# A change to a kernel

A Trainium2 kernel in Tile. Each change is traced through the code before it is run; then its result is given, and at the end why.

## The inputs

From the reference program:

~~~python
D_MODEL = 1024
BATCH = 1
SEQ = 128
DEPTH = 2
DEC_BATCH = 1
DEC_SEQ = 1024
PAST_LEN = 256
GRID_W = 64
N_EVEN = (DEPTH + 1) // 2
N_ODD = DEPTH // 2
DA_HEADS = 4
DA_QK = 64
DA_V = 2 * DA_QK
DA_WIDTH = DA_HEADS * DA_V
S5_WIDTH = D_MODEL - DA_WIDTH
S5_CH = 16
S5_GROUPS = S5_WIDTH // S5_CH
S5_STATE = 64
IN_WIDTH = 3 * DA_WIDTH + S5_WIDTH
POOL_WINDOWS = (2, 4, 8, 16)
POOL_GROUPS = len(POOL_WINDOWS)
POOL_CH = D_MODEL // POOL_GROUPS
FF_HIDDEN = 4 * D_MODEL
N_MOD = 6
ROPE_BASE = 10000.0
Q_BLOCK = 128
EPS = 1e-6
kernel_name = 'hybrid_diffattn_s5_pool_diffusion_step'
~~~

The reference program's inputs, by name, type and shape:

~~~text
x_prompt: float32 [1, 128, 1024]
x_sample: float32 [1, 1024, 1024]
cache_k: float32 [1, 1, 256, 4, 128]
cache_v: float32 [1, 1, 256, 4, 128]
state_s5: float32 [1, 1, 2, 32, 64, 2]
c: float32 [1, 1024]
c_ctx: float32 [1024]
mod_w: float32 [2, 1024, 6144]
mod_b: float32 [2, 6144]
norm_g: float32 [2, 2, 1024]
mix_w_in: float32 [1, 1024, 2048]
mix_w_out: float32 [1, 1024, 1024]
diff_lambda_qk: float32 [1, 4, 64]
diff_subln_g: float32 [1, 128]
s5_lambda_re: float32 [1, 2, 32, 64]
s5_lambda_im: float32 [1, 2, 32, 64]
s5_log_dt: float32 [1, 2, 32]
s5_b_re: float32 [1, 2, 32, 64, 16]
s5_b_im: float32 [1, 2, 32, 64, 16]
s5_c_re: float32 [1, 2, 32, 16, 64]
s5_c_im: float32 [1, 2, 32, 16, 64]
s5_d: float32 [1, 512]
s5_w_glu: float32 [1, 512, 512]
pool_w: float32 [1, 4, 256, 256]
pool_scale: float32 [1, 1024]
ff_w1: float32 [2, 1024, 4096]
ff_w2: float32 [2, 4096, 1024]
final_norm_g: float32 [1024]
~~~

## The kernel

This version passes the check below. Parts that the changes do not touch are left out, as marked.

~~~python
import math
import numpy as np
import concourse.bass as bass
import concourse.tile as tile
from concourse import mybir
from concourse.masks import make_identity
F32 = mybir.dt.float32
F32R = mybir.dt.float32r
I32 = mybir.dt.int32
AF = mybir.ActivationFunctionType
ALU = mybir.AluOpType
AX = mybir.AxisListType
PSUM = bass.MemoryType.PSUM
DRAM = bass.MemoryType.DRAM
D = 1024
KT = 8
TL, TX = 1024, 128
NTOK = TL + TX
NB = 3
BN = 384
HEADS = 4
PAST = 256
KEYS = TL + PAST
G = 32
C8 = 8
NCL, NCX = TL // C8, TX // C8
UC = NCL + 1 + NCX
SLOTS = UC + 1
FF = 4096
NFF = FF // 128
EPS = 1e-6
RB = 3
LAM_INIT = 0.8 - 0.6 * math.exp(-0.3 * 0)
WINDOWS = (2, 4, 8, 16)
MAGIC = 12582912.0
SEGS = [[(0, BN, 0)], [(0, BN, 0)], [(0, 256, 0), (256, BN, 1)]]
def build(nc, tc, a, o, probe=None):
    V, A, T, P = nc.vector, nc.scalar, nc.tensor, nc.gpsimd
    dma = nc.sync.dma_start
    def pr(name, ap):
        if probe is not None:
            probe(nc, name, ap)
    class Pool:
        def __init__(self, name, side=None, space=None, waits="tile"):
            kw = dict(name=name, bufs=1)
            if waits is not None:
                kw["reuse_waits"] = waits
            if space is not None:
                kw["space"] = space
            if side is not None:
                kw["side"] = side
            self.cm = tc.tile_pool(**kw)
            self.p = self.cm.__enter__()
        def __call__(self, shape, dt, name, bufs=1, tag=None):
            return self.p.tile(shape, dt, name=name, tag=tag or name, bufs=bufs)
        def close(self):
            self.cm.__exit__(None, None, None)
    def tt(e, out, x, y, op):
        e.tensor_tensor(out, x, y, op=op)
    def stt(e, out, x, s, y, op0, op1):
        e.scalar_tensor_tensor(out, x, s, y, op0=op0, op1=op1)
    dr = Pool("dram", space=DRAM, waits=None)
    uS = dr([512, C8, UC], F32, "uS")
    yS = dr([G, 128, UC], F32, "yS")
# ... lines 65 to 69 left out
    cS = dr([KT, 128, NTOK], F32, "cS")
    K = Pool("consts", side="left")
    ident = K([128, 128], F32, "ident")
# ... lines 73 to 84 left out
    def part(n, pat=None, **kw):
        v = pack[:, off[0]:off[0] + n]
        off[0] += n
        return v.rearrange(pat, **kw) if pat else v
# ... lines 89 to 95 left out
    dskip = part(4)
# ... lines 97 to 105 left out
    W = Pool("W", side="left")
    WA = [Pool("WA", side="left")]
    WB = [2]
    GB = [3]
    YB = [1]
    H = Pool("H", side="left")
    psn = Pool("psn", side="left", space=PSUM)
    def bcast(ap, shape):
        return ap.to_broadcast(shape)
    def table_set(name):
        return nc.scalar.preload_act_table_set(name)
    table_set("silu_and_others")
    IT = Pool("inT", side="right")
    inT = IT([128, G, 2, 128], F32, "inT")
    S = Pool("s5p", side="right")
# ... lines 121 to 131 left out
        V.tensor_scalar(k, t, 1.4426950408889634, MAGIC, op0=ALU.mult, op1=ALU.add)
# ... lines 133 to 136 left out
        V.tensor_scalar(p, r, cf[7], None, op0=ALU.mult)
        for i in (6, 5, 4, 3, 2, 1):
            stt(V, p, p, cf[i], r, ALU.add, ALU.mult)
        V.tensor_scalar(p, p, 1.0, None, op0=ALU.add)
        V.tensor_scalar(k, k, 127.0 + 8388608.0, None, op0=ALU.add)
        V.tensor_scalar(k.bitcast(I32), k.bitcast(I32), 23, None, op0=ALU.logical_shift_left)
# ... lines 143 to 165 left out
    V.tensor_scalar(kk, kk, MAGIC, None, op0=ALU.add)
# ... lines 167 to 169 left out
    c1 = 6.28125
# ... lines 171 to 181 left out
    tt(V, pw[:, :, 1], trig, mag[:, None, :].to_broadcast([128, 2, G]), ALU.mult)
    def cmul(e, ore, oim, xr, xi, yr, yi, tmp, neg_im=False):
        tt(e, ore, xr, yr, ALU.mult)
        tt(e, tmp, xi, yi, ALU.mult)
        tt(e, ore, ore, tmp, ALU.subtract)
        tt(e, oim, xr, yi, ALU.mult)
        tt(e, tmp, xi, yr, ALU.mult)
        tt(e, oim, oim, tmp, ALU.add)
# ... lines 190 to 212 left out
    tt(V, fden[:, 2], am1, lim, ALU.mult)
    tt(V, ff[:, 1], ff[:, 1], fden[:, 2], ALU.subtract)
    tt(V, ff, ff, fden[:, 0:1].to_broadcast([128, 2, G]), ALU.mult)
    bb = S([128, 2, G + 1, 16], F32, "bb")
    V.memset(bb[:, :, G], 0.0)
    big = S([128, 512], F32, "in_t", bufs=2)
    bgv = big.rearrange("p (g h) -> p g h", g=G)
    fb = lambda j: ff[:, j, :, None].to_broadcast([128, G, 16])
    cmul(V, bb[:, 0, :G], bb[:, 1, :G], fb(0), fb(1), braw[:, 0], braw[:, 1], bgv)
    pin = S([128, 2, C8, G], F32, "pin")
    pout = S([128, 2, C8, G], F32, "pout")
    V.tensor_copy(pin[0:64], pw[0:64, :, 0:8][:, :, ::-1])
    V.tensor_copy(pin[64:128], pw[64:128, :, 0:8])
    V.tensor_copy(pout[0:64], pw[0:64, :, 1:9])
    V.tensor_copy(pout[64:128], pw[64:128, :, 1:9][:, :, ::-1])
    A.activation(csil[:, :, 0:2], cs, AF.Silu)
    V.memset(csil[:, :, 2:32], 0.0)
    def mod_chunk(layer, n):
        gp = lambda shape, nm: psn(shape, F32, nm, bufs=GB[0], tag="g") if psn is not None else pT([128, 512], F32, "tp", bufs=2)
        pm = gp([128, 512], "pm")
        for k2 in range(4):
            raw = W([128, 2, 512], F32, "raw", bufs=RB)
            dma(raw, a["mod_w"][layer, n, k2])
            for j in range(2):
                k = 2 * k2 + j
                g = k % 4
                T.matmul(pm[32 * g:32 * g + 32], csil[:, k], raw[:, j], start=k < 4, stop=k >= 4,
                         tile_position=(0, 32 * g))
        ms = K([128, 512], F32, "ms", bufs=1)
        A.activation(ms, pm, AF.Copy)
        p2 = gp([128, 4, 2], "p2")
        p2 = p2 if psn is not None else p2[:, 0:8].rearrange("p (a b) -> p a b", a=4)
        for j in range(4):
            T.matmul(p2[:, j], ms[:, 128 * j:128 * j + 128], sel2, start=True, stop=True)
        tt(V, modc[layer][:, 4 * n:4 * n + 4], p2, modb[:, layer, 4 * n:4 * n + 4, None].to_broadcast([128, 4, 2]),
           ALU.add)
    def scale_vec(i):
        layer, half = divmod(i, 2)
        s = modc[layer][:, (3 * half + 1) * 8:(3 * half + 2) * 8]
        stt(V, avec[i], s, 1.0, ng[:, i, :, None].to_broadcast([128, KT, 2]), ALU.add, ALU.mult)
    def norm_stats(xb, sc, tag, nb=2):
        ps = psn([128, BN], F32, "nps", bufs=GB[0], tag="g")
        for k in range(KT):
            sq = sc([128, BN], F32, tag[0], bufs=nb)
            A.activation(sq, xb[:, k], AF.Square)
            g = k % 4
            T.matmul(ps[32 * g:32 * g + 32], ones32, sq, start=k < 4, stop=k >= 4, tile_position=(0, 32 * g))
        s4 = sc([128, BN], F32, tag[1], bufs=nb)
        A.activation(s4, ps, AF.Copy)
        pb = psn([128, BN], F32, "npb", bufs=GB[0], tag="g")
        T.matmul(pb, selbc, s4, start=True, stop=True)
        y = sc([128, BN], F32, tag[2], bufs=YB[0])
        A.activation(y, pb, AF.Ln, bias=epsc)
        A.activation(y, y, AF.Exp, scale=-0.5)
        u = sc([128, BN], F32, tag[1], bufs=nb)
        tt(V, u, y, y, ALU.mult)
        stt(V, u, pb, epsc, u, ALU.add, ALU.mult)
        V.tensor_scalar(u, u, -0.5, 1.5, op0=ALU.mult, op1=ALU.add)
        tt(V, y, y, u, ALU.mult)
        return y
    def norm_apply(b, xb, y, i, shift, sc, tag, hi, lo, nb=2):
        for k in range(KT):
            t = sc([128, BN], F32, tag, bufs=nb)
            for s0, s1, r in SEGS[b]:
                stt(V, t[:, s0:s1], xb[:, k, s0:s1], avec[i][:, k, r:r + 1], y[:, s0:s1], ALU.mult, ALU.mult)
                A.activation(hi[:, k, s0:s1], t[:, s0:s1], AF.Identity, bias=shift[:, k, r:r + 1])
                stt(V, lo[:, k, s0:s1], t[:, s0:s1], shift[:, k, r:r + 1], hi[:, k, s0:s1], ALU.add, ALU.subtract)
    def weights(src, shape, scale=None, nm="w"):
        raw = W(shape, F32, "raw", bufs=RB)
        dma(raw, src)
        hi = WA[0](shape, F32R, nm + "h", bufs=WB[0])
        lo = WA[0](shape, F32R, nm + "l", bufs=WB[0])
        if scale is None:
            A.activation(hi, raw, AF.Copy)
            tt(V, lo, raw, hi, ALU.subtract)
        else:
            A.activation(hi, raw, AF.Copy, scale=scale)
            stt(V, lo, raw, scale, hi, ALU.mult, ALU.subtract)
        return hi, lo
    def mm3(p, w, x, nk, order=None):
        n = 0
        for k in order or range(nk):
            for wi, xi in ((0, 0), (0, 1), (1, 0)):
                T.matmul(p, w[wi][:, k], x[xi][:, k], start=n == 0, stop=n == 3 * nk - 1)
                n += 1
    hb, wu = [], []
    shift0 = modc[0][:, 0:8]
    for b in range(NB):
        xb = X0([128, KT, BN], F32, "x0", bufs=2)
        if b == 0:
            mod_chunk(0, 0)
        for k in range(0, KT, 4):
            dma(xb[:, k:k + 4], a["x"][b][:, k:k + 4])
        if b == 0:
            for n in range(1, 4):
                mod_chunk(0, n)
            scale_vec(0)
        if b < 2:
            wu.append(weights(a["w_in"][b], [128, KT, 128]))
        y = norm_stats(xb, X0, ("sq", "sq", "y"), 3)
        hi = H([128, KT, BN], F32R, f"hi{b}")
        lo = H([128, KT, BN], F32R, f"lo{b}")
# ... lines 315 to 317 left out
    def table(e, src, pwr, g0):
        xri = S([128, 2, 4, C8, 16], F32, "in_ri", bufs=2)
        xr, xi = xri[:, 0], xri[:, 1]
        tmp = S([128, 512], F32, "in_t", bufs=2).rearrange("p (g s h) -> p g s h", g=4, s=C8)
        sh = [128, 4, C8, 16]
        q = lambda j: pwr[:, j, :, g0:g0 + 4].rearrange("p s g -> p g s")[:, :, :, None].to_broadcast(sh)
        w = lambda j: src[j][:, g0:g0 + 4, None, :].to_broadcast(sh)
        return xr, xi, tmp, q, w, e
# ... lines 326 to 373 left out
    R = Pool("mix", side="left")
    UM = Pool("um", side="left")
    ST = R([128, 2, G, SLOTS], F32, "ST")
    U = [R([128, 8, UC], F32, f"U{i}") for i in range(4)]
# ... lines 378 to 396 left out
    for g0 in range(0, G, 3):
        n = min(3, G - g0)
        for ri in range(2):
# ... lines 400 to 406 left out
            A.activation(s[64:128, :, NCL + 2:UC + 1], p[64:128, :n, NCL + 1:UC][:, :, ::-1], AF.Copy)
            V.memset(s[64:128, :, NCL + 1:NCL + 2], 0.0)
    pin_.close()
    IT.close()
    RP = Pool("rope", side="right")
    SO = Pool("s5o", side="right")
    cos = RP([128, NTOK], F32, "cos")
    sin = RP([128, NTOK], F32, "sin")
    dma(cos, a["cos"])
    dma(sin, a["sin"])
    rp = lambda shape, dt, name: RP(shape, dt, name, bufs=7, tag="rp")
    def scan_step(j):
        sh = [128, 2, G]
        if j < NCX:
            cur = ST[:, :, :, j:j + NCL + 2:NCL + 1]
            nxt = ST[:, :, :, j + 1:j + NCL + 3:NCL + 1]
            sh = sh + [2]
            ar, ai = ar8[:, :, :, None].to_broadcast(sh), ai8[:, :, :, None].to_broadcast(sh)
        else:
            cur, nxt, ar, ai = ST[:, :, :, j], ST[:, :, :, j + 1], ar8, ai8
        t1 = RP(sh, F32, "sc1", bufs=2)
        t2 = RP(sh, F32, "sc2", bufs=2)
        tt(V, t1, cur, ar, ALU.mult)
        tt(V, t2, cur[:, ::-1], ai, ALU.mult)
        tt(V, t1, t1, t2, ALU.add)
        tt(V, nxt, nxt, t1, ALU.add)
    pvt = Pool("pvt", side="right", space=PSUM)
    py = Pool("py", side="right", space=PSUM)
    def proj_tile(h, kind):
        w = weights(a["w_in"][4 + 3 * h + kind], [128, KT, 128], scale=0.125 if kind == 0 else None)
        for b in range(NB):
            p = pmm([128, BN], F32, "pmm", bufs=4)
            mm3(p, w, hb[b], KT)
            if kind < 2:
                cb, sb = cos[:, b * BN:(b + 1) * BN], sin[:, b * BN:(b + 1) * BN]
                zs = rp([128, BN], F32, "zs")
                A.activation(zs[0:64], p[64:128], AF.Copy)
                A.activation(zs[64:128], p[0:64], AF.Copy)
                t = rp([128, BN], F32, "rt")
                tt(V, t, p, cb, ALU.mult)
                tt(P, zs, zs, sb, ALU.mult)
                tt(P, t, t, zs, ALU.add)
                hi = rp([128, BN], F32R, "rhi")
                lo = rp([128, BN], F32R, "rlo")
                A.activation(hi, t, AF.Copy)
                tt(V, lo, t, hi, ALU.subtract)
                for i, x in enumerate((hi.bitcast(F32), lo.bitcast(F32))):
                    if kind == 0:
                        dma(qS[h, i].rearrange("x m r c -> (x m r) c")[:, b * BN:(b + 1) * BN], x)
                        continue
                    kd = kS[h, i].rearrange("x m r c -> (x m r) c")
                    if b < 2:
                        dma(kd[:, b * BN:(b + 1) * BN], x)
                    else:
                        dma(kd[:, 768:1024], x[:, 0:256])
                        dma(kd[:, KEYS:KEYS + TX], x[:, 256:384])
                if kind == 1 and b == 2:
                    dma(o["nk"][h], t[:, 256:384])
# ... lines 465 to 484 left out
        raw = rp([128, PAST], F32, "craw")
        dma(raw, a[("", "cache_k", "cache_v")[kind]][h])
        hi = rp([128, PAST], F32R, "chi")
        lo = rp([128, PAST], F32R, "clo")
# ... lines 489 to 495 left out
    def s5_out(oc):
        g0 = 4 * oc
        orr = SO([128, 4, 128], F32, "orr", bufs=2)
        oii = SO([128, 4, 128], F32, "oii", bufs=2)
        mt = SO([128, 4, 128], F32, "mt", bufs=2)
        dma(orr, oS[0, g0:g0 + 4].rearrange("g p m -> p g m"))
        dma(oii, oS[1, g0:g0 + 4].rearrange("g p m -> p g m"))
        dma(mt, mS[g0:g0 + 4].rearrange("g s h x -> (s h) g x"))
        yb = SO([128, 4, UC], F32, "yb", bufs=1)
        for g2 in range(2):
            gg = g0 + 2 * g2
            E = SO([128, 2, 2, UC], F32, "E", bufs=2)
            V.tensor_copy(E[0:64], ST[0:64, :, gg:gg + 2, 0:UC])
            A.activation(E[64:128, :, :, 0:NCL], ST[64:128, :, gg:gg + 2, 0:NCL][:, :, :, ::-1], AF.Copy)
            A.activation(E[64:128, :, :, NCL + 1:UC], ST[64:128, :, gg:gg + 2, NCL + 1:UC][:, :, :, ::-1], AF.Copy)
            V.memset(E[64:128, :, :, NCL:NCL + 1], 0.0)
            p = py([128, 2, UC], F32, "py", bufs=2)
            for j in range(2):
                gi = 2 * g2 + j
                g = g0 + gi
                T.matmul(p[:, j], mt[:, gi], U[g // 8][:, g % 8], start=True, stop=False)
                T.matmul(p[:, j], orr[:, gi], E[:, 0, j], start=False, stop=False)
                T.matmul(p[:, j], oii[:, gi], E[:, 1, j], start=False, stop=True)
            A.activation(yb[:, 2 * g2:2 * g2 + 2], p, AF.Copy)
        dma(yS[g0:g0 + 4].rearrange("g p c -> p g c"), yb)
    step = 0
    for i in range(12):
        proj_tile(*divmod(i, 3))
        if i < 8:
            for _ in range(16):
                scan_step(step)
                step += 1
        if i == 7:
            sfin = RP([128, 2, G], F32, "sfin")
            V.tensor_copy(sfin, ST[:, :, :, UC])
            dma(o["ns"], sfin)
        if i >= 8:
            s5_out(2 * (i - 8))
            s5_out(2 * (i - 8) + 1)
    assert step == NCL
    py.close()
    pvt.close()
    pmm.close()
    SO.close()
    RP.close()
    R.close()
    H.close()
    WA[0].close()
    GP = Pool("glu", side="left")
    WA[0] = GP
    AT = Pool("att", side="right")
    pS = Pool("pS", side="left", space=PSUM)
    ofs = {}
    last_exp = [None]
    SP = [pS([128, KEYS], F32, f"SP{m}") for m in range(2)]
    pT = Pool("pT", side="right", space=PSUM)
    work = [(h, qb) for h in range(HEADS) for qb in range(9)]
    hd, st = {}, {}
    def load_head(h):
        Q = [AT([128, NTOK], F32R, f"Q{m}", bufs=2) for m in range(2)]
        Kd = [AT([128, KEYS + TX], F32R, f"Kd{m}", bufs=2) for m in range(2)]
        Kl = AT([128, KEYS + TX], F32R, "Kl", bufs=2)
        Vv = [AT([128, 11, 128], F32R, f"V{m}", bufs=2) for m in range(2)]
        cast = nc.gpsimd.dma_start
        cast(Q[0], qS[h, :, :, 0])
        cast(Q[1][0:64], qS[h, 1, :, 1])
        cast(Q[1][64:128], qS[h, 0, :, 1])
        for m in range(2):
            for half in range(2):
                cast(Kd[m][64 * half:64 * half + 64], kS[h, 0, :, m])
        for m in range(2):
            cast(Kl[64 * m:64 * m + 64], kS[h, 1, :, m])
            cast(Vv[m], vS[h, m])
        l1 = AT([128, 9], F32, "l1", bufs=2)
        hd[h] = (Q, Kd, Kl, Vv, l1)
    def stage_a(i):
        h, qb = work[i]
        Q, Kd, Kl, Vv, l1 = hd[h]
        q0 = 128 * qb
        nm = AT([128, 2], F32, "nm", bufs=2)
        ll = AT([128, 2], F32, "ll", bufs=2)
        ee = []
        for m in range(2):
            if qb < 8:
                cuts, n, k0 = [0, 512, 1024, KEYS], KEYS, 0
            else:
                cuts, n, k0 = [0, TX], TX, KEYS
            pr_ = slice(64 * m, 64 * m + 64)
            for c0, c1 in zip(cuts[:-1], cuts[1:]):
                T.matmul(SP[m][:, c0:c1], Q[m][:, q0:q0 + 128], Kd[m][:, k0 + c0:k0 + c1],
                         start=True, stop=False)
                T.matmul(SP[m][:, c0:c1], Q[m][pr_, q0:q0 + 128], Kl[pr_, k0 + c0:k0 + c1],
                         start=False, stop=True)
            s = SP[m][:, 0:n]
            V.tensor_reduce(nm[:, m:m + 1], s, AX.X, ALU.max, negate=True)
            e = AT([128, KEYS], F32, f"e{m}", bufs=3 - m)
            last_exp[0] = A.activation(e[:, :n], s, AF.Exp, bias=nm[:, m:m + 1], accum_out=ll[:, m:m + 1])
            ee.append(e[:, :n])
        cf = AT([128, 1], F32, "cf", bufs=2)
        V.reciprocal(cf, ll[:, 1:2])
        V.tensor_scalar(cf, cf, ll[:, 0:1], lamn, op0=ALU.mult, op1=ALU.mult)
        V.tensor_copy(l1[:, qb:qb + 1], ll[:, 0:1])
        A.activation(ee[1], ee[1], AF.Identity, scale=cf)
        tt(P, ee[0], ee[0], ee[1], ALU.add)
        st[i] = ee[0]
    wt = {}
    def stage_b(i):
        h, qb = work[i]
        Q, Kd, Kl, Vv, l1 = hd[h]
        w = st.pop(i)
        odd = qb % 2 if qb < 8 else 0
        if odd == 0:
            wt[h] = [AT([128, 10, 256], F32R, f"wt{j}", bufs=1) for j in range(2)]
        wh, wl = wt[h]
        nk = 10 if qb < 8 else 1
        for k0 in range(0, nk, 4):
            n = min(4, nk - k0)
            pt = pT([128, 4, 128], F32, "tp", bufs=2)
            for j in range(n):
                T.transpose(pt[:, j], w[:, 128 * (k0 + j):128 * (k0 + j + 1)], ident)
            c = slice(128 * odd, 128 * odd + 128)
            A.activation(wh[:, k0:k0 + n, c], pt[:, :n], AF.Copy)
            tt(V, wl[:, k0:k0 + n, c], pt[:, :n], wh[:, k0:k0 + n, c], ALU.subtract)
        if odd == 0 and qb < 8:
            return
        N = 256 if qb < 8 else 128
        po = pT([128, 512], F32, "tp", bufs=2)
        n = 0
        for k in range(nk):
            kv = k if qb < 8 else 10
            for vi, wi in ((0, 0), (0, 1), (1, 0)):
                T.matmul(po[:, :N], Vv[vi][:, kv], wt[h][wi][:, k, :N], start=n == 0, stop=n == 3 * nk - 1)
                n += 1
        if h not in ofs:
            ofs[h] = AT([128, NTOK], F32, "of", bufs=1)
        A.activation(ofs[h][:, 128 * (qb - odd):128 * (qb - odd) + N], po[:, :N], AF.Copy)
    def head_norm(h):
        l1, of = hd[h][4], ofs[h]
        pv = pT([128, 512], F32, "tp", bufs=2)
        for b in range(NB):
            sq = AT([128, BN], F32, "osq", bufs=2)
            A.activation(sq, of[:, b * BN:(b + 1) * BN], AF.Square)
            for j in range(3):
                T.matmul(pv[:, 3 * b + j:3 * b + j + 1], sq[:, 128 * j:128 * j + 128], ones32[:, 0:1],
                         start=True, stop=True)
        vv = AT([128, 3, 9], F32, "vv", bufs=2)
        v, y, u = vv[:, 0], vv[:, 1], vv[:, 2]
        stt(V, v, l1, EPS * 128.0, l1, ALU.mult, ALU.mult)
        tt(V, v, v, pv[:, 0:9], ALU.add)
        V.tensor_scalar(v, v, 1.0 / 128.0, None, op0=ALU.mult)
        V.tensor_scalar(y.bitcast(I32), v.bitcast(I32), 1, None, op0=ALU.logical_shift_right)
        V.tensor_scalar(y.bitcast(I32), y.bitcast(I32), -1.0, float(0x5F3759DF), op0=ALU.mult, op1=ALU.add)
        for _ in range(4):
            tt(V, u, y, y, ALU.mult)
            tt(V, u, u, v, ALU.mult)
            V.tensor_scalar(u, u, -0.5, 1.5, op0=ALU.mult, op1=ALU.add)
            tt(V, y, y, u, ALU.mult)
        for b in range(NB):
            pb = pT([128, 512], F32, "tp", bufs=2)
            for j in range(3):
                T.matmul(pb[:, 128 * j:128 * j + 128], y[:, 3 * b + j:3 * b + j + 1].to_broadcast([128, 128]), ident,
                         start=True, stop=True)
            ob = of[:, b * BN:(b + 1) * BN]
            stt(V, ob, ob, sgc, pb[:, :BN], ALU.mult, ALU.mult)
            dma(cS[h][:, b * BN:(b + 1) * BN], ob)
    sgc = AT([128, 1], F32, "sgc")
    V.tensor_scalar(sgc, subg, 1.0 - LAM_INIT, None, op0=ALU.mult)
    ghi = GP([128, 4, NTOK], F32R, "ghi")
    glo = GP([128, 4, NTOK], F32R, "glo")
    def s5_gelu(i):
        for half in range(2):
            ts_ = slice(4 * half, 4 * half + 4)
            uf = GP([128, 4, UC], F32, "uf", bufs=1)
            yf = GP([128, 4, UC], F32, "yf", bufs=1)
            dma(uf, uS[128 * i:128 * i + 128, ts_])
            for g in range(8):
                dma(yf[16 * g:16 * g + 16], yS[8 * i + g].rearrange("(t x) c -> x t c", t=C8)[:, ts_])
            stt(V, yf, uf, dskip[:, i:i + 1], yf, ALU.mult, ALU.add)
            for (u0, u1, c0, c1) in ((0, NCL, 0, TL), (NCL + 1, UC, TL, NTOK)):
                w = u1 - u0
                q = GP([128, 4 * NCL], F32, "gq", bufs=1)[:, 0:4 * w].rearrange("p (s c) -> p s c", s=4)
                g_ = uf.rearrange("p s c -> p (s c)")[:, 0:4 * w].rearrange("p (s c) -> p s c", s=4)
                y_ = yf[:, :, u0:u1]
                A.activation(q, y_, AF.Square)
                P.tensor_scalar(q, q, 0.044715, 1.0, op0=ALU.mult, op1=ALU.add)
                tt(P, q, q, y_, ALU.mult)
                A.activation(q, q, AF.Tanh, scale=math.sqrt(2.0 / math.pi))
                stt(V, g_, q, 1.0, y_, ALU.add, ALU.mult)
                hv = ghi[:, i, c0:c1].rearrange("p (c s) -> p s c", s=C8)[:, ts_]
                lv = glo[:, i, c0:c1].rearrange("p (c s) -> p s c", s=C8)[:, ts_]
                A.activation(hv, g_, AF.Copy, scale=0.5)
                stt(V, lv, g_, 0.5, hv, ALU.mult, ALU.subtract)
    wg = {}
    def s5_glu(i, b):
        if b == 0:
            wg[i] = weights(a["w_glu"][i], [128, 4, 128], nm="g")
        c0 = b * BN
        p = pT([128, 512], F32, "tp", bufs=2)
        mm3(p[:, :BN], wg[i], (ghi[:, :, c0:c0 + BN], glo[:, :, c0:c0 + BN]), 4)
        sg = GP([128, BN], F32, "sg", bufs=1)
        A.activation(sg, p[:, :BN], AF.Tanh, scale=0.5)
        so = GP([128, BN], F32, "so", bufs=1)
        tt(P, so, ghi[:, i, c0:c0 + BN], glo[:, i, c0:c0 + BN], ALU.add)
        P.tensor_scalar(sg, sg, 0.5, 0.5, op0=ALU.mult, op1=ALU.add)
        tt(P, so, so, sg, ALU.mult)
        dma(cS[4 + i][:, c0:c0 + BN], so)
    psn = None
    fill = {}
    for n in range(8):
        fill.setdefault(2 + 2 * n, []).append(lambda n=n: mod_chunk(0, 4 + n))
    for i in range(4):
        fill.setdefault(18 + i, []).append(lambda i=i: s5_gelu(i))
    for n in range(12):
        fill.setdefault(23 + n, []).append(lambda n=n: s5_glu(*divmod(n, 3)))
    load_head(0)
    LAG = 2
    nw = len(work)
    for i in range(nw + LAG):
        if i < nw:
            h, qb = work[i]
            if qb == 3 and h + 1 < HEADS:
                load_head(h + 1)
            stage_a(i)
        if i >= LAG:
            stage_b(i - LAG)
            if work[i - LAG][1] == 8:
                head_norm(work[i - LAG][0])
        for f in fill.get(i, []):
            f()
    scale_vec(1)
    pT.close()
    pS.close()
    AT.close()
    GP.close()
    XP = Pool("xp", side="left")
    BK = Pool("blk", side="left")
    HP = Pool("hid", side="right")
    psn = Pool("ps2", side="left", space=PSUM)
    GB[0] = 2
    YB[0] = 2
    with tc.issue_after(last_exp[0].ins):
        lnexp = table_set("natural_log_exp_and_others")
    tc_ln = tc.issue_after(lnexp.ins)
    tc_ln.__enter__()
    CX = Pool("catx", side="right")
    WA[0] = Pool("WO", side="right")
    WB[0] = 3
    p1 = lambda shape: psn(shape, F32, "p1", bufs=2)
    p2 = lambda shape: psn(shape, F32, "p2", bufs=4)
    hid = lambda shape, dt, nm: HP(shape, dt, nm, bufs=4)
    x = []
    for b in range(NB):
        xb = XP([128, KT, BN], F32, f"x{b}")
        dma(xb, a["x"][b])
        x.append(xb)
    cat = []
    blk = lambda: BK([128, KT, BN], F32R, "blk", bufs=6)
    for b in range(NB):
        if b == 0:
            cat.append((CX([128, KT, BN], F32R, "c0h"), CX([128, KT, BN], F32R, "c0l")))
        else:
            cat.append((blk(), blk()))
    KORD = (4, 5, 6, 7, 0, 1, 2, 3)
    for b in range(NB):
        for k in KORD:
            src = hid([128, BN], F32, ("ph", "pl")[k % 2])
            dma(src, cS[k][:, b * BN:(b + 1) * BN])
            A.activation(cat[b][0][:, k], src, AF.Copy)
            tt(V, cat[b][1][:, k], src, cat[b][0][:, k], ALU.subtract)
    def add_to(b, k, p, gate):
        for s0, s1, r in SEGS[b]:
            stt(V, x[b][:, k, s0:s1], p[:, s0:s1], gate[:, k, r:r + 1], x[b][:, k, s0:s1], ALU.mult, ALU.add)
    def norm_block(i, b):
        shift = modc[i // 2][:, 24 * (i % 2):24 * (i % 2) + 8]
        y = norm_stats(x[b], HP, ("r", "s", "y"))
        hi, lo = blk(), blk()
        norm_apply(b, x[b], y, i, shift, HP, "r", hi, lo)
        return hi, lo
    h1 = []
    wo = {}
    order = [(d, b) for d in range(5) for b in range(NB)] + [(d, b) for b in range(NB) for d in range(5, KT)]
    for d, b in order:
        if d not in wo:
            wo[d] = weights(a["w_out"][d], [128, KT, 128])
        p = p2([128, BN])
        mm3(p, wo[d], cat[b], KT, KORD)
        add_to(b, d, p, modc[0][:, 16:24])
        if d == KT - 1:
            h1.append(norm_block(1, b))
    WA[0].close()
    CX.close()
    WA[0] = Pool("W1", side="right")
    W2 = Pool("W2", side="right")
    def mlp(layer, h, after, extra=None):
        gate = modc[layer][:, 40:48]
        prev = None
        def second(w2, b, hd_):
            for d in range(KT):
                p = p2([128, BN])
                n = 0
                for j in range(2):
                    for wi, hi_ in ((0, 0), (0, 1), (1, 0)):
                        T.matmul(p, w2[j][wi][:, d], hd_[j][hi_], start=n == 0, stop=n == 5)
                        n += 1
                add_to(b, d, p, gate)
        for c in range(NFF // 2):
            w1 = [weights(a["w1"][layer, 2 * c + j], [128, KT, 128]) for j in range(2)]
            w2 = []
            for j in range(2):
                raw = W([128, KT, 128], F32, "raw", bufs=RB)
                dma(raw, a["w2"][layer, 2 * c + j].rearrange("p (k m) -> p k m", k=KT))
                hi = W2([128, KT, 128], F32R, "w2h", bufs=3)
                lo = W2([128, KT, 128], F32R, "w2l", bufs=3)
                A.activation(hi, raw, AF.Copy)
                tt(V, lo, raw, hi, ALU.subtract)
                w2.append((hi, lo))
            for b in range(NB):
                hh = []
                for j in range(2):
                    p = p1([128, BN])
                    mm3(p, w1[j], h[b], KT)
                    r = HP([128, BN], F32, "r", bufs=2)
                    A.activation(r, p, AF.Relu)
                    ph = hid([128, BN], F32R, "ph")
                    A.activation(ph, r, AF.Square)
                    s = HP([128, BN], F32, "s", bufs=2)
                    tt(V, s, r, r, ALU.mult)
                    pl = hid([128, BN], F32R, "pl")
                    tt(V, pl, s, ph, ALU.subtract)
                    hh.append((ph, pl))
                if prev is not None:
                    second(*prev)
                    if c == NFF // 2 - 1 and b > 0:
                        after(b - 1)
                prev = (w2, b, hh)
            if extra is not None:
                extra(c)
        second(*prev)
        after(NB - 1)
    hs = []
    def after_mlp0(b):
        if b == 0:
            scale_vec(2)
            scale_vec(3)
            tt(V, gps, modc[1][:, 16:24], pscale[:, :, None].to_broadcast([128, KT, 2]), ALU.mult)
        hs.append(norm_block(2, b))
# ... lines 842 to 846 left out
    for i in range(10):
        s0 = 112 * i if i < 9 else TL
        c0, c1 = (8 if 0 < i < 9 else 0), (120 if i < 8 else 128)
# ... lines 850 to 859 left out
        for gp in range(2):
# ... lines 861 to 872 left out
        for hf in range(2):
            p = p2([128, 4, 128])
            for d in range(4):
                g = 2 * hf + d // 2
                T.matmul(p[:, d, c0:c1], ys[g][:, 128 * (d % 2):128 * (d % 2) + 128], band[:, g, c0:c1],
                         start=True, stop=True)
            for d in range(4):
                dd = 4 * hf + d
                t0 = s0 + c0
                while t0 < s0 + c1:
                    b_ = t0 // BN
                    t1 = min(s0 + c1, (b_ + 1) * BN)
                    xs = x[b_][:, dd, t0 - b_ * BN:t1 - b_ * BN]
                    r = int(i == 9)
                    stt(V, xs, p[:, d, t0 - s0:t1 - s0], gps[:, dd, r:r + 1], xs, ALU.mult, ALU.add)
                    t0 = t1
        if i in (3, 6, 9):
            h2.append(norm_block(3, len(h2)))
    def final(b):
        y = norm_stats(x[b], HP, ("r", "s", "y"))
        for k in range(KT):
            ot = hid([128, BN], F32, ("ph", "pl")[k % 2])
            stt(V, ot, x[b][:, k], ng[:, 4, k:k + 1], y, ALU.mult, ALU.mult)
            dma(o["y"][b][:, k], ot)
    mlp(1, h2, final)
    tc_ln.__exit__(None, None, None)
    W2.close()
    WA[0].close()
    HP.close()
    psn.close()
    BK.close()
    XP.close()
    W.close()
    K.close()
    dr.close()
def rope_perm():
    p = np.zeros(128, np.int64)
    for m in range(2):
        for half in range(2):
            for r in range(16):
                i = m * 32 + half * 16 + r
                p[i] = m * 64 + half * 32 + r
                p[i + 64] = m * 64 + half * 32 + r + 16
    return p
def rope_tables():
    half = 32
    inv = (1.0 / (10000.0 ** (np.arange(0, half, 2, dtype=np.float32) / np.float32(half)))).astype(np.float32)
    t = np.arange(TL)
    pos = [(t // 64).astype(np.float32), (t % 64).astype(np.float32)]
    cos = np.ones((128, NTOK), np.float32)
    sin = np.zeros((128, NTOK), np.float32)
    for m in range(2):
        for hf in range(2):
            for r in range(16):
                i = m * 32 + hf * 16 + r
                ang = (pos[hf] * inv[r]).astype(np.float32)
                c, s = np.cos(ang).astype(np.float32), np.sin(ang).astype(np.float32)
                cos[i, :TL] = cos[i + 64, :TL] = c
                sin[i, :TL] = -s
                sin[i + 64, :TL] = s
    return cos, sin
def band_table():
    e = np.zeros((128, 4, 128), np.float32)
    for g, w in enumerate(WINDOWS):
        for t in range(128):
            lo, hi = max(t - w // 2, 0), min(t + w // 2, 128)
            e[lo:hi, g, t] = np.float32(1.0) / np.float32(hi - lo)
            e[t, g, t] -= np.float32(1.0)
    return e
# ... lines 942 to 970 left out
    tiles = [win[:, 1536 + 128 * i:1536 + 128 * i + 128] for i in range(4)]
# ... lines 972 to 976 left out
    a["w_in"] = c(np.stack([sta(w) for w in tiles]))
    wo = inp["mix_w_out"][0]
    a["w_out"] = c(np.stack([sta(wo[:, 128 * d:128 * d + 128]) for d in range(KT)]))
    wg = inp["s5_w_glu"][0]
# ... lines 981 to 990 left out
OUTS = {"y": (NB, 128, KT, BN), "nk": (HEADS, 128, TX), "nv": (HEADS, 128, TX), "ns": (128, 2, G)}
def results(r):
    c = np.ascontiguousarray
    tok = r["y"].transpose(0, 3, 2, 1).reshape(NTOK, D)
    perm = rope_perm()
    nk = np.empty_like(r["nk"])
    nk[:, perm] = r["nk"]
    return (c(tok[TL:][None]), c(tok[:TL][None]), c(nk.transpose(2, 0, 1)[None, None]),
            c(r["nv"].transpose(2, 0, 1)[None, None]),
            c(r["ns"].reshape(2, 64, 2, G).transpose(0, 3, 1, 2)[None, None]))
def kernel(**inputs):
# ... lines 1002 to 1006 left out
    a = {n: nc.dram_tensor(f"in_{n}_dram", v.shape, mybir.dt.from_np(v.dtype), kind="ExternalInput").ap()
         for n, v in arrays.items()}
    o = {n: nc.dram_tensor(f"out_{n}_dram", s, F32, kind="ExternalOutput").ap() for n, s in OUTS.items()}
# ... lines 1010 to 1014 left out
~~~

## The check

Each version is built for the chip and then run in the instruction-level simulator with its race detector on. The run must end, and the outputs must be finite and agree with the reference within bounds. A version can fail by a data race, a semaphore race, a deadlock, NaN or inf, wrong values, a read of memory that it has not written, or a refusal by the build. The simulator fills memory that was never written with NaN and refuses most reads of bytes that still belong to an earlier tile. Tile gives a tile its slot at its first write; tiles of one tag take their slots in the order in which the code first writes them, while other ready work may be reordered; a deadlock over slots is found when the kernel is built.

## Change 1, to the kernel above

~~~diff
--- before.py
+++ after.py
@@ -228,7 +228,7 @@
     A.activation(csil[:, :, 0:2], cs, AF.Silu)
     V.memset(csil[:, :, 2:32], 0.0)
     def mod_chunk(layer, n):
-        gp = lambda shape, nm: psn(shape, F32, nm, bufs=GB[0], tag="g") if psn is not None else pT([128, 512], F32, "tp", bufs=2)
+        gp = lambda shape, nm: psn(shape, F32, nm, bufs=GB[0], tag="g")
         pm = gp([128, 512], "pm")
         for k2 in range(4):
             raw = W([128, 2, 512], F32, "raw", bufs=RB)
@@ -241,7 +241,6 @@
         ms = K([128, 512], F32, "ms", bufs=1)
         A.activation(ms, pm, AF.Copy)
         p2 = gp([128, 4, 2], "p2")
-        p2 = p2 if psn is not None else p2[:, 0:8].rearrange("p (a b) -> p a b", a=4)
         for j in range(4):
             T.matmul(p2[:, j], ms[:, 128 * j:128 * j + 128], sel2, start=True, stop=True)
         tt(V, modc[layer][:, 4 * n:4 * n + 4], p2, modb[:, layer, 4 * n:4 * n + 4, None].to_broadcast([128, 4, 2]),
@@ -280,8 +279,9 @@
     def weights(src, shape, scale=None, nm="w"):
         raw = W(shape, F32, "raw", bufs=RB)
         dma(raw, src)
-        hi = WA[0](shape, F32R, nm + "h", bufs=WB[0])
-        lo = WA[0](shape, F32R, nm + "l", bufs=WB[0])
+        nb = WB[0] if nm == "w" else 1
+        hi = WA[0](shape, F32R, nm + "h", bufs=nb)
+        lo = WA[0](shape, F32R, nm + "l", bufs=nb)
         if scale is None:
             A.activation(hi, raw, AF.Copy)
             tt(V, lo, raw, hi, ALU.subtract)
@@ -431,9 +431,14 @@
         tt(V, t1, t1, t2, ALU.add)
         tt(V, nxt, nxt, t1, ALU.add)
     pvt = Pool("pvt", side="right", space=PSUM)
-    py = Pool("py", side="right", space=PSUM)
+    psn = Pool("psm", side="right", space=PSUM)
+    GB[0] = 2
+    wq = {}
+    def proj_weights(i):
+        if i < 12:
+            wq[i] = weights(a["w_in"][4 + i], [128, KT, 128], scale=0.125 if i % 3 == 0 else None)
     def proj_tile(h, kind):
-        w = weights(a["w_in"][4 + 3 * h + kind], [128, KT, 128], scale=0.125 if kind == 0 else None)
+        w = wq.pop(3 * h + kind)
         for b in range(NB):
             p = pmm([128, BN], F32, "pmm", bufs=4)
             mm3(p, w, hb[b], KT)
@@ -519,9 +524,15 @@
             A.activation(yb[:, 2 * g2:2 * g2 + 2], p, AF.Copy)
         dma(yS[g0:g0 + 4].rearrange("g p c -> p g c"), yb)
     step = 0
+    proj_weights(0)
     for i in range(12):
+        if i == 8:
+            psn.close()
+            py = Pool("py", side="right", space=PSUM)
         proj_tile(*divmod(i, 3))
+        proj_weights(i + 1)
         if i < 8:
+            mod_chunk(0, 4 + i)
             for _ in range(16):
                 scan_step(step)
                 step += 1
@@ -533,6 +544,7 @@
             s5_out(2 * (i - 8))
             s5_out(2 * (i - 8) + 1)
     assert step == NCL
+    scale_vec(1)
     py.close()
     pvt.close()
     pmm.close()
@@ -541,8 +553,8 @@
     R.close()
     H.close()
     WA[0].close()
-    GP = Pool("glu", side="left")
-    WA[0] = GP
+    BA = Pool("blkA", side="left")
+    ga = [BA([128, KT, BN], F32R, "blk", bufs=3) for _ in range(NB)]
     AT = Pool("att", side="right")
     pS = Pool("pS", side="left", space=PSUM)
     ofs = {}
@@ -568,67 +580,74 @@
             cast(Vv[m], vS[h, m])
         l1 = AT([128, 9], F32, "l1", bufs=2)
         hd[h] = (Q, Kd, Kl, Vv, l1)
-    def stage_a(i):
+    cur = {}
+    def scores(i, m):
         h, qb = work[i]
         Q, Kd, Kl, Vv, l1 = hd[h]
         q0 = 128 * qb
-        nm = AT([128, 2], F32, "nm", bufs=2)
-        ll = AT([128, 2], F32, "ll", bufs=2)
-        ee = []
-        for m in range(2):
-            if qb < 8:
-                cuts, n, k0 = [0, 512, 1024, KEYS], KEYS, 0
-            else:
-                cuts, n, k0 = [0, TX], TX, KEYS
-            pr_ = slice(64 * m, 64 * m + 64)
-            for c0, c1 in zip(cuts[:-1], cuts[1:]):
-                T.matmul(SP[m][:, c0:c1], Q[m][:, q0:q0 + 128], Kd[m][:, k0 + c0:k0 + c1],
-                         start=True, stop=False)
-                T.matmul(SP[m][:, c0:c1], Q[m][pr_, q0:q0 + 128], Kl[pr_, k0 + c0:k0 + c1],
-                         start=False, stop=True)
-            s = SP[m][:, 0:n]
-            V.tensor_reduce(nm[:, m:m + 1], s, AX.X, ALU.max, negate=True)
-            e = AT([128, KEYS], F32, f"e{m}", bufs=3 - m)
-            last_exp[0] = A.activation(e[:, :n], s, AF.Exp, bias=nm[:, m:m + 1], accum_out=ll[:, m:m + 1])
-            ee.append(e[:, :n])
+        if m == 0:
+            cur[i] = (AT([128, 2], F32, "nm", bufs=2), AT([128, 2], F32, "ll", bufs=2), [])
+        nm, ll, ee = cur[i]
+        if qb < 8:
+            cuts, n, k0 = ((0, 512), (512, 1024), (1024, KEYS)), KEYS, 0
+        else:
+            cuts, n, k0 = ((0, TX),), TX, KEYS
+        pr_ = slice(64 * m, 64 * m + 64)
+        for c0, c1 in cuts:
+            T.matmul(SP[m][:, c0:c1], Q[m][:, q0:q0 + 128], Kd[m][:, k0 + c0:k0 + c1], start=True, stop=False)
+            T.matmul(SP[m][:, c0:c1], Q[m][pr_, q0:q0 + 128], Kl[pr_, k0 + c0:k0 + c1], start=False, stop=True)
+        s = SP[m][:, 0:n]
+        V.tensor_reduce(nm[:, m:m + 1], s, AX.X, ALU.max, negate=True)
+        e = AT([128, KEYS], F32, f"e{m}", bufs=3 - m)
+        last_exp[0] = A.activation(e[:, :n], s, AF.Exp, bias=nm[:, m:m + 1], accum_out=ll[:, m:m + 1])
+        ee.append(e[:, :n])
+    def combine(i):
+        h, qb = work[i]
+        nm, ll, ee = cur.pop(i)
         cf = AT([128, 1], F32, "cf", bufs=2)
         V.reciprocal(cf, ll[:, 1:2])
         V.tensor_scalar(cf, cf, ll[:, 0:1], lamn, op0=ALU.mult, op1=ALU.mult)
-        V.tensor_copy(l1[:, qb:qb + 1], ll[:, 0:1])
+        V.tensor_copy(hd[h][4][:, qb:qb + 1], ll[:, 0:1])
         A.activation(ee[1], ee[1], AF.Identity, scale=cf)
         tt(P, ee[0], ee[0], ee[1], ALU.add)
         st[i] = ee[0]
     wt = {}
-    def stage_b(i):
+    def turn(i, k0):
         h, qb = work[i]
-        Q, Kd, Kl, Vv, l1 = hd[h]
-        w = st.pop(i)
         odd = qb % 2 if qb < 8 else 0
-        if odd == 0:
+        nk = 10 if qb < 8 else 1
+        if k0 >= nk:
+            return
+        if odd == 0 and k0 == 0:
             wt[h] = [AT([128, 10, 256], F32R, f"wt{j}", bufs=1) for j in range(2)]
         wh, wl = wt[h]
+        n = min(4, nk - k0)
+        pt = pT([128, 4, 128], F32, "tp", bufs=2)
+        for j in range(n):
+            T.transpose(pt[:, j], st[i][:, 128 * (k0 + j):128 * (k0 + j + 1)], ident)
+        c = slice(128 * odd, 128 * odd + 128)
+        A.activation(wh[:, k0:k0 + n, c], pt[:, :n], AF.Copy)
+        tt(V, wl[:, k0:k0 + n, c], pt[:, :n], wh[:, k0:k0 + n, c], ALU.subtract)
+    pos = {}
+    def values(i, ka, kb):
+        h, qb = work[i]
+        if qb < 8 and qb % 2 == 0:
+            return
+        Vv = hd[h][3]
         nk = 10 if qb < 8 else 1
-        for k0 in range(0, nk, 4):
-            n = min(4, nk - k0)
-            pt = pT([128, 4, 128], F32, "tp", bufs=2)
-            for j in range(n):
-                T.transpose(pt[:, j], w[:, 128 * (k0 + j):128 * (k0 + j + 1)], ident)
-            c = slice(128 * odd, 128 * odd + 128)
-            A.activation(wh[:, k0:k0 + n, c], pt[:, :n], AF.Copy)
-            tt(V, wl[:, k0:k0 + n, c], pt[:, :n], wh[:, k0:k0 + n, c], ALU.subtract)
-        if odd == 0 and qb < 8:
-            return
         N = 256 if qb < 8 else 128
-        po = pT([128, 512], F32, "tp", bufs=2)
-        n = 0
-        for k in range(nk):
+        if ka == 0:
+            pos[i] = pT([128, 512], F32, "tp", bufs=2)
+        for k in range(ka, min(kb, nk)):
             kv = k if qb < 8 else 10
             for vi, wi in ((0, 0), (0, 1), (1, 0)):
-                T.matmul(po[:, :N], Vv[vi][:, kv], wt[h][wi][:, k, :N], start=n == 0, stop=n == 3 * nk - 1)
-                n += 1
-        if h not in ofs:
-            ofs[h] = AT([128, NTOK], F32, "of", bufs=1)
-        A.activation(ofs[h][:, 128 * (qb - odd):128 * (qb - odd) + N], po[:, :N], AF.Copy)
+                T.matmul(pos[i][:, :N], Vv[vi][:, kv], wt[h][wi][:, k, :N], start=(k, vi, wi) == (0, 0, 0),
+                         stop=(k, vi) == (nk - 1, 1))
+        if ka < nk <= kb:
+            if h not in ofs:
+                ofs[h] = AT([128, NTOK], F32, "of", bufs=1)
+            t0 = 128 * (qb + 1) - N
+            A.activation(ofs[h][:, t0:t0 + N], pos.pop(i)[:, :N], AF.Copy)
     def head_norm(h):
         l1, of = hd[h][4], ofs[h]
         pv = pT([128, 512], F32, "tp", bufs=2)
@@ -660,75 +679,56 @@
             dma(cS[h][:, b * BN:(b + 1) * BN], ob)
     sgc = AT([128, 1], F32, "sgc")
     V.tensor_scalar(sgc, subg, 1.0 - LAM_INIT, None, op0=ALU.mult)
-    ghi = GP([128, 4, NTOK], F32R, "ghi")
-    glo = GP([128, 4, NTOK], F32R, "glo")
     def s5_gelu(i):
-        for half in range(2):
-            ts_ = slice(4 * half, 4 * half + 4)
-            uf = GP([128, 4, UC], F32, "uf", bufs=1)
-            yf = GP([128, 4, UC], F32, "yf", bufs=1)
-            dma(uf, uS[128 * i:128 * i + 128, ts_])
-            for g in range(8):
-                dma(yf[16 * g:16 * g + 16], yS[8 * i + g].rearrange("(t x) c -> x t c", t=C8)[:, ts_])
-            stt(V, yf, uf, dskip[:, i:i + 1], yf, ALU.mult, ALU.add)
-            for (u0, u1, c0, c1) in ((0, NCL, 0, TL), (NCL + 1, UC, TL, NTOK)):
-                w = u1 - u0
-                q = GP([128, 4 * NCL], F32, "gq", bufs=1)[:, 0:4 * w].rearrange("p (s c) -> p s c", s=4)
-                g_ = uf.rearrange("p s c -> p (s c)")[:, 0:4 * w].rearrange("p (s c) -> p s c", s=4)
-                y_ = yf[:, :, u0:u1]
-                A.activation(q, y_, AF.Square)
-                P.tensor_scalar(q, q, 0.044715, 1.0, op0=ALU.mult, op1=ALU.add)
-                tt(P, q, q, y_, ALU.mult)
-                A.activation(q, q, AF.Tanh, scale=math.sqrt(2.0 / math.pi))
-                stt(V, g_, q, 1.0, y_, ALU.add, ALU.mult)
-                hv = ghi[:, i, c0:c1].rearrange("p (c s) -> p s c", s=C8)[:, ts_]
-                lv = glo[:, i, c0:c1].rearrange("p (c s) -> p s c", s=C8)[:, ts_]
-                A.activation(hv, g_, AF.Copy, scale=0.5)
-                stt(V, lv, g_, 0.5, hv, ALU.mult, ALU.subtract)
-    wg = {}
-    def s5_glu(i, b):
-        if b == 0:
-            wg[i] = weights(a["w_glu"][i], [128, 4, 128], nm="g")
-        c0 = b * BN
-        p = pT([128, 512], F32, "tp", bufs=2)
-        mm3(p[:, :BN], wg[i], (ghi[:, :, c0:c0 + BN], glo[:, :, c0:c0 + BN]), 4)
-        sg = GP([128, BN], F32, "sg", bufs=1)
-        A.activation(sg, p[:, :BN], AF.Tanh, scale=0.5)
-        so = GP([128, BN], F32, "so", bufs=1)
-        tt(P, so, ghi[:, i, c0:c0 + BN], glo[:, i, c0:c0 + BN], ALU.add)
-        P.tensor_scalar(sg, sg, 0.5, 0.5, op0=ALU.mult, op1=ALU.add)
-        tt(P, so, so, sg, ALU.mult)
-        dma(cS[4 + i][:, c0:c0 + BN], so)
-    psn = None
-    fill = {}
-    for n in range(8):
-        fill.setdefault(2 + 2 * n, []).append(lambda n=n: mod_chunk(0, 4 + n))
-    for i in range(4):
-        fill.setdefault(18 + i, []).append(lambda i=i: s5_gelu(i))
-    for n in range(12):
-        fill.setdefault(23 + n, []).append(lambda n=n: s5_glu(*divmod(n, 3)))
+        uf = AT([128, C8, UC], F32, "uf")
+        yf = AT([128, C8, UC], F32, "yf")
+        q = AT([128, C8, UC], F32, "gq")
+        dma(uf, uS[128 * i:128 * i + 128])
+        for g in range(8):
+            dma(yf[16 * g:16 * g + 16], yS[8 * i + g].rearrange("(t x) c -> x t c", t=C8))
+        stt(V, yf, uf, dskip[:, i:i + 1], yf, ALU.mult, ALU.add)
+        A.activation(q, yf, AF.Square)
+        P.tensor_scalar(q, q, 0.044715, 1.0, op0=ALU.mult, op1=ALU.add)
+        tt(P, q, q, yf, ALU.mult)
+        A.activation(q, q, AF.Tanh, scale=math.sqrt(2.0 / math.pi))
+        stt(V, uf, q, 1.0, yf, ALU.add, ALU.mult)
+        for u0, u1, b, c0 in ((0, 48, 0, 0), (48, 96, 1, 0), (96, 128, 2, 0), (NCL + 1, UC, 2, 256)):
+            c1 = c0 + 8 * (u1 - u0)
+            hv = ga[b][:, i, c0:c1].rearrange("p (c s) -> p s c", s=C8)
+            lv = ga[b][:, 4 + i, c0:c1].rearrange("p (c s) -> p s c", s=C8)
+            A.activation(hv, uf[:, :, u0:u1], AF.Copy, scale=0.5)
+            stt(V, lv, uf[:, :, u0:u1], 0.5, hv, ALU.mult, ALU.subtract)
+    fill = {5 + 6 * i: [lambda i=i: s5_gelu(i)] for i in range(4)}
     load_head(0)
     LAG = 2
     nw = len(work)
-    for i in range(nw + LAG):
+    for i in range(nw + LAG + 1):
+        t, v = i - LAG, i - LAG
         if i < nw:
             h, qb = work[i]
             if qb == 3 and h + 1 < HEADS:
                 load_head(h + 1)
-            stage_a(i)
-        if i >= LAG:
-            stage_b(i - LAG)
-            if work[i - LAG][1] == 8:
-                head_norm(work[i - LAG][0])
+            scores(i, 0)
+        if 0 <= t < nw:
+            turn(t, 0)
+        if i < nw:
+            scores(i, 1)
+            combine(i)
+        if 0 <= t < nw:
+            turn(t, 4)
+            turn(t, 8)
+        if 0 <= v < nw:
+            values(v, 0, 4)
+            values(v, 4, 10)
+            if work[v][1] == 8:
+                head_norm(work[v][0])
         for f in fill.get(i, []):
             f()
-    scale_vec(1)
     pT.close()
     pS.close()
     AT.close()
-    GP.close()
     XP = Pool("xp", side="left")
-    BK = Pool("blk", side="left")
+    BB = Pool("blkB", side="left")
     HP = Pool("hid", side="right")
     psn = Pool("ps2", side="left", space=PSUM)
     GB[0] = 2
@@ -739,7 +739,7 @@
     tc_ln.__enter__()
     CX = Pool("catx", side="right")
     WA[0] = Pool("WO", side="right")
-    WB[0] = 3
+    WB[0] = 2
     p1 = lambda shape: psn(shape, F32, "p1", bufs=2)
     p2 = lambda shape: psn(shape, F32, "p2", bufs=4)
     hid = lambda shape, dt, nm: HP(shape, dt, nm, bufs=4)
@@ -749,15 +749,23 @@
         dma(xb, a["x"][b])
         x.append(xb)
     cat = []
-    blk = lambda: BK([128, KT, BN], F32R, "blk", bufs=6)
+    blk2 = lambda: (BA([128, KT, BN], F32R, "blk", bufs=3), BB([128, KT, BN], F32R, "blk", bufs=3))
+    KORD = (4, 5, 6, 7, 0, 1, 2, 3)
+    wgl = [weights(a["w_glu"][i], [128, 4, 128], nm=f"g{i}") for i in range(4)]
     for b in range(NB):
-        if b == 0:
-            cat.append((CX([128, KT, BN], F32R, "c0h"), CX([128, KT, BN], F32R, "c0l")))
-        else:
-            cat.append((blk(), blk()))
-    KORD = (4, 5, 6, 7, 0, 1, 2, 3)
-    for b in range(NB):
-        for k in KORD:
+        cat.append((CX([128, KT, BN], F32R, "c0h"), CX([128, KT, BN], F32R, "c0l")) if b == 0 else blk2())
+        for i in range(4):
+            p = p1([128, BN])
+            mm3(p, wgl[i], (ga[b][:, 0:4], ga[b][:, 4:8]), 4)
+            sg = HP([128, BN], F32, "r", bufs=2)
+            A.activation(sg, p, AF.Tanh, scale=0.5)
+            so = HP([128, BN], F32, "s", bufs=2)
+            tt(V, so, ga[b][:, i], ga[b][:, 4 + i], ALU.add)
+            V.tensor_scalar(sg, sg, 0.5, 0.5, op0=ALU.mult, op1=ALU.add)
+            tt(V, so, so, sg, ALU.mult)
+            A.activation(cat[b][0][:, 4 + i], so, AF.Copy)
+            tt(V, cat[b][1][:, 4 + i], so, cat[b][0][:, 4 + i], ALU.subtract)
+        for k in KORD[4:]:
             src = hid([128, BN], F32, ("ph", "pl")[k % 2])
             dma(src, cS[k][:, b * BN:(b + 1) * BN])
             A.activation(cat[b][0][:, k], src, AF.Copy)
@@ -768,12 +776,12 @@
     def norm_block(i, b):
         shift = modc[i // 2][:, 24 * (i % 2):24 * (i % 2) + 8]
         y = norm_stats(x[b], HP, ("r", "s", "y"))
-        hi, lo = blk(), blk()
+        hi, lo = blk2()
         norm_apply(b, x[b], y, i, shift, HP, "r", hi, lo)
         return hi, lo
     h1 = []
     wo = {}
-    order = [(d, b) for d in range(5) for b in range(NB)] + [(d, b) for b in range(NB) for d in range(5, KT)]
+    order = [(d, b) for d in range(6) for b in range(NB)] + [(d, b) for b in range(NB) for d in range(6, KT)]
     for d, b in order:
         if d not in wo:
             wo[d] = weights(a["w_out"][d], [128, KT, 128])
@@ -785,6 +793,7 @@
     WA[0].close()
     CX.close()
     WA[0] = Pool("W1", side="right")
+    WB[0] = 3
     W2 = Pool("W2", side="right")
     def mlp(layer, h, after, extra=None):
         gate = modc[layer][:, 40:48]
@@ -900,8 +909,9 @@
     WA[0].close()
     HP.close()
     psn.close()
-    BK.close()
+    BB.close()
     XP.close()
+    BA.close()
     W.close()
     K.close()
     dr.close()
~~~

### Trace

1. The diff in order.
 - `mod_chunk`: `gp` always takes `psn`, tag `g`; the pT branch goes.
 - `weights`: only `nm == "w"` uses `WB[0]`; other names get one buffer.
 - Projection: `psm` (PSUM, right, `GB[0] = 2`) replaces `py` for i = 0..7. Weights come through `wq`, one tile ahead. `mod_chunk(0, 4 + i)` moves in. `py` opens at i = 8. `scale_vec(1)` moves up.
 - `BA` ("blkA", three [128, 8, 384] tiles `ga`) replaces `GP`.
 - Attention is split into `scores`, `combine`, `turn`, `values`.
 - `s5_gelu` handles all 145 columns and 8 steps at once, in AT tags `uf`, `yf`, `gq`, and writes `ga`.
 - GLU moves after attention, writing `cat[b][:, 4 + i]` directly. `blk2` takes hi from `BA`, lo from `BB`. `WB[0]` is 2, then 3; `order` splits at 6.
 - Closes: BB, XP, BA.

2. Projection PSUM. `pmm` has 4 buffers, `py` had 2, and `psm` has tag `g` with 2 one-bank buffers. So banks in use do not rise. At i = 8 `psn.close()` precedes `py = Pool(...)`, both on top of `pvt` on the right side, so the stack order holds. Who calls `mod_chunk` while `psn` is closed? After the first block loop the calls are i = 0..7 only, then layer 1 through `mlp`'s extra, when `psn` is `ps2`. The attention fill holds only `s5_gelu`. Closed. Where the first `psn` is closed is in lines left out; the old `psn = None` with no close implies it was closed before.

3. Weights ahead. `proj_weights(0)` fills `wq[0]`; trip 0 pops it, then `proj_weights(1)`. Trip 1 pops 1 and loads 2, whose slot is that of 0 (two buffers), whose matmuls were all traced before. Trip 11 calls `proj_weights(12)`, which does nothing. Index `4 + i` equals `4 + 3 * h + kind`, and `i % 3 == 0` equals kind 0. The `raw` ring of 3 has each user traced right after its DMA. No cycle.

4. Modulation data. Chunks 0..3 are done in the first block loop, chunks 4..11 in trips 0..7. `scale_vec(1)` reads `modc[0]` columns 32:40, which chunks 8 and 9 write in trips 4 and 5. `norm_block(1)` reads shift 24:32, chunks 6 and 7. The gate 40:48 is chunks 10 and 11. All are traced before their reads.

5. Attention, head 0. Trip 0: `scores(0, 0)` creates nm, ll; `scores(0, 1)`; `combine(0)` sets `st[0]`. Trip 2: t = v = 0, and `turn(0, 0)` allocates wt and turns 4 blocks, `turn(0, 4)` 4 more, `turn(0, 8)` 2. `values(0, ...)` returns since qb = 0 is even. Trip 3: `turn(1, ...)` fills columns 128:256, `values(1, 0, 4)` allocates `pos[1]` and runs k = 0..3, `values(1, 4, 10)` runs 4..9. Start only at (0, 0, 0); stop at k = 9, vi = 1, the last of the 30 matmuls. Eviction: 0 < 10 <= 4 is false, 4 < 10 <= 10 true, once. `t0` = 128 * 2 - 256 = 0.
 qb = 8: nk = 1, `turn(t, 4)` returns; `values(v, 0, 4)` evicts as 0 < 1 <= 4; the second call has an empty range and 4 < 1 is false. `t0` = 1152 - 128 = 1024. Last trip i = 38: t = 36 is not below nw = 36, so nothing happens.

6. Slots there. Does `e0` with 3 buffers suffice when `scores(i, 0)` precedes `turn(i - 2, 0)`? Live are i, i-1, i-2; i-3 was fully turned in the previous trip. `e1` has 2 and is finished in `combine`. `tp` has 2: `pos` is taken only after all turns of the trip, and no other `tp` tile is requested before it is evicted. A new wt pair at an even qb follows the `values` of the odd one. The name `cur` is also a local of `scan_step`, which assigns it, so there is no clash. Closed.

7. `s5_gelu`. The DMA fills `uf` [128, 8, 145] and eight 16-partition strips cover `yf`. Is column 128, the separator, ever unwritten? The old code also loaded it and ran `stt(V, yf, ...)` over it; `yb` copies the whole of `p`, and `V.memset(E[64:128, :, :, NCL:NCL + 1], 0.0)` with `E[0:64]` covers its state. Its result is never stored in `ga`. Stores: u 0:48 to b0 0:384, 48:96 to b1, 96:128 to b2 0:256, 129:145 to b2 256:384. Each block is filled, with rows i and 4 + i for i = 0..3, thus all 8 rows. Operand shapes [128, 8, w] agree. The engines touch SBUF only.

8. Slots of `BA`. First writes go ga0, ga1, ga2 in `s5_gelu(0)`. Then cat1 hi needs ga0, whose last reads are in the b = 0 GLU, traced before cat1 is first written. cat2 hi takes ga1 after the b = 1 GLU. The first norm block takes ga2 after b = 2. The next takes cat1, read last at (7, 1) just before `norm_block(1, 1)`, then cat2 likewise. `BB` runs cat1, cat2, h0, then cat1's slot. No wait points backwards. `blk2` for b = 2 is requested while ga[2] is still read, but ga[2]'s slot is not the one needed.

9. GLU. `mm3(p, wgl[i], (ga[b][:, 0:4], ga[b][:, 4:8]), 4)`: w is [128, 4, 128], x rows are [128, 384], the output 1536 bytes, one bank. PSUM: p1 2, p2 4, g 2, eight banks. Vector and scalar engines do the rest, with at most one PSUM input. Rows 4..7 of cat come from here, and `KORD[4:]` = 0..3 come from cS, which `head_norm` writes. So nothing reads the now unwritten cS[4..7]. Tanh follows the load of `natural_log_exp_and_others`. The Trainium skill, "ScalarE: Activation LUTs", says a function absent from the active set gives wrong data, but the back end puts a load before each activation that needs one. That costs time; the values stand.

10. w_out. With 2 buffers, `order` finishes d = 0..5 one by one and keeps only wo[6] and wo[7] alive over the b loop. Two suffice. `WB[0] = 3` is set before the MLP.

11. SBUF while WO is open. XP, BA, BB 3 * 36864 = 110592; W 12288; HP 8 * 1536 + 6 * 1536 = 21504; CX 24576; WO 16384 for w plus 4 * 2 * 2048 = 16384 for g. Sum 201728. The usable 208 KiB is about 212,800, leaving about 11,100 for `consts` and any HP tags in lines left out. Printed constants such as ident 512, ms 2048, modc 768 and csil 1024 are far below that, but the whole cannot be formed. The MLP phase stays at 193536 plus the same. In attention, AT is about 143100, W and BA 49152, roughly 192300 plus constants. It stays open only as a risk.

12. Weighing. No fault follows from the printed lines. The riskiest new access is cat1's write into ga0's slot, closed by the b = 0 GLU reads being traced first. The remaining doubt is the space sum of step 11, with the unseen tags. The forecast is a pass.

Verdict before the run: it passes the check (chance of passing: 77 in 100).

### Result

The version passed the check.

## Why change 1 passed

A near version deadlocked:

~~~text
DeadlockException: Deadlock detected!
Tile wh_7852 (needed by I-7854, InstActivation from kernel.py::286) is waiting for a slot of tag 'wh' (without tag= or offset=, a tile's tag is its name) of pool 'WO' (bufs=2); all of that tag's slots are held by wh_7788, wh_7820.
Tile raw_8298 (needed by I-8299, InstDMACopy from kernel.py::798) is waiting for a slot of tag 'raw' (without tag= or offset=, a tile's tag is its name) of pool 'W' (bufs=3); all of that tag's slots are held by raw_7850, raw_8286, raw_8292.
If the tiles on a line above must be live at the same time, raise bufs= for their tag or give some of them another tag.
  line 1003, in kernel: with tile.TileContext(nc) as tc:
~~~

From that version to this one (the hunks that bear on the fault; 2 others are left out):

~~~diff
--- before.py
+++ after.py
@@ -765,5 +782,5 @@
     h1 = []
     wo = {}
-    order = [(d, b) for d in range(5) for b in range(NB)] + [(d, b) for b in range(NB) for d in range(5, KT)]
+    order = [(d, b) for d in range(6) for b in range(NB)] + [(d, b) for b in range(NB) for d in range(6, KT)]
     for d, b in order:
         if d not in wo:
~~~

The easiest place to break is the number of `w_out` weight pairs alive at once. The change lowers `WB[0]` to 2 while pool WO is open. `order` ends with `for b in range(NB) for d in range(6, KT)`, so only `wo[6]` and `wo[7]` are used again for each b. Each of `wo[0]` to `wo[5]` finishes its three blocks before the next, so two slots suffice.

The near version differs there only in `range(5)` and `range(5, KT)`. Then `wo[5]`, `wo[6]` and `wo[7]` must all live from b = 0 to b = 2: three pairs for two slots. The message says `wh_7852` waits for tag `wh` of pool WO (bufs=2), held by `wh_7788` and `wh_7820`; likely `wo[7]` behind `wo[5]` and `wo[6]`. `wo[5]` is freed only after (5, 1) and (5, 2), whose `p2` tiles are first written after the one of (7, 0), which needs `wo[7]`. The `raw` line is likely a consequence: `raw_7850` is probably the unread source of the blocked pair, and later loads hold the other two slots.

The deciding rule, from the code and the check's slot order: where the later uses of a tag's earlier tiles wait behind work that needs the new tile, tiles of that tag live at once must not exceed its bufs. The kernel before the change also had `range(5)`, but `WB[0] = 3` protected it.

The trace in hindsight. The forecast was right. Step 10 decided it: two buffers, six `wo` pairs finished one by one, only `wo[6]` and `wo[7]` kept. The recount of step 11 holds: 110592 + 12288 + 21504 + 24576 + 16384 + 16384 = 201728, leaving about 11,100 of about 212,800. Step 12 ranks the reuse of ga0's slot as riskiest, whereas the near version broke at the place step 10 closed. Step 10 is terse and does not say that a third live pair would block. Step 2 inferred the first `psn` close from left-out lines, and step 11 left the constants unsummed; the pass settles both for this build, along with the slot order of steps 6 and 8. No chip run is shown.

To carry over. When a change lowers `bufs` for a weight tag, walk the loop order and count, at each load, the new tile plus the earlier tiles of that tag that are still used later. Where the later uses of those earlier tiles wait behind work that needs the new tile, that count must not exceed the new bufs, as with `WB[0] = 2` and `range(6, KT)`.
